# A change to a kernel

A Trainium2 kernel in Tile. Each change is traced through the code before it is run; then its result is given, and at the end why.

## The reference

~~~python
import math
import jax, jax.numpy as jnp
from jax import lax
import numpy as np
D_MODEL = 1024
BATCH = 1
SEQ = 512
DEPTH = 1
PLE_DIM = 256
HEAD_DIM = 64
A_Q_HEADS = 8
A_KV_HEADS = 2
A_GROUP = A_Q_HEADS // A_KV_HEADS
A_WINDOW = 128
B_HEADS = 8
B_PATTERNS = ((128, 1), (512, 4), (2048, 16))
N_HEADS_TOTAL = A_Q_HEADS + B_HEADS
A_Q = A_Q_HEADS * HEAD_DIM
A_KV = A_KV_HEADS * HEAD_DIM
B_W = B_HEADS * HEAD_DIM
D_IN = A_Q + 2 * A_KV + 3 * B_W
D_MIX = A_Q + B_W
D_FF = 2816
NUM_BUCKETS = 32
MAX_DISTANCE = 2048
BLOCK = 128
EPS = 1e-6
NEG_INF = -1e30
kernel_name = "hymba_swa_sink_dilated_macaron_layer"
def rms_norm(x, g):
    xf = x.astype(jnp.float32)
    y = xf * lax.rsqrt(jnp.mean(xf * xf, axis=-1, keepdims=True) + EPS)
    return (y * g.astype(jnp.float32)).astype(x.dtype)
def swiglu(x, w_gu, w_down):
    g, u = jnp.split(x @ w_gu, 2, axis=-1)
    return (jax.nn.silu(g) * u) @ w_down
def t5_bucket(dist):
    max_exact = NUM_BUCKETS // 2
    n = jnp.maximum(dist, 0)
    nf = jnp.maximum(n, 1).astype(jnp.float32)
    large = max_exact + (jnp.log(nf / max_exact) / math.log(MAX_DISTANCE / max_exact)
                         * (NUM_BUCKETS - max_exact)).astype(jnp.int32)
    large = jnp.minimum(large, NUM_BUCKETS - 1)
    return jnp.where(n < max_exact, n, large)
def banded_attention(q, k, v, rel_bias, max_dist, stride):
    n, L, hkv, grp, dh = q.shape
    bq = math.gcd(L, BLOCK)
    nb = L // bq
    nk = bq + max_dist
    pad = ((0, 0), (max_dist, 0), (0, 0), (0, 0))
    k_pad = jnp.pad(k, pad)
    v_pad = jnp.pad(v, pad)
    key_idx = jnp.arange(nb)[:, None] * bq + jnp.arange(nk)[None, :]
    kb = k_pad[:, key_idx]
    vb = v_pad[:, key_idx]
    qb = q.reshape(n, nb, bq, hkv, grp, dh)
    logits = jnp.einsum('nbqhgd,nbkhd->nbhgqk', qb, kb,
                        preferred_element_type=jnp.float32) * (dh ** -0.5)
    rel = jnp.arange(bq)[:, None] + max_dist - jnp.arange(nk)[None, :]
    bias = rel_bias[t5_bucket(rel * stride)].astype(jnp.float32)
    bias = bias.reshape(bq, nk, hkv, grp).transpose(2, 3, 0, 1)
    in_band = (rel >= 0) & (rel <= max_dist)
    key_pos = key_idx - max_dist
    valid = in_band[None] & (key_pos >= 0)[:, None, :]
    logits = jnp.where(valid[None, :, None, None], logits + bias, NEG_INF)
    m = jnp.max(logits, axis=-1)
    pr = jnp.exp(logits - m[..., None])
    s = jnp.sum(pr, axis=-1)
    o = jnp.einsum('nbhgqk,nbkhd->nbqhgd', pr, vb.astype(jnp.float32))
    o = o.reshape(n, L, hkv, grp, dh)
    m = m.transpose(0, 1, 4, 2, 3).reshape(n, L, hkv, grp)
    s = s.transpose(0, 1, 4, 2, 3).reshape(n, L, hkv, grp)
    return o, m, s
def to_classes(t, r):
    b, s = t.shape[:2]
    rest = t.shape[2:]
    t = jnp.moveaxis(t.reshape((b, s // r, r) + rest), 2, 1)
    return t.reshape((b * r, s // r) + rest)
def from_classes(t, b, r):
    n, L = t.shape[:2]
    rest = t.shape[2:]
    t = jnp.moveaxis(t.reshape((b, r, L) + rest), 1, 2)
    return t.reshape((b, L * r) + rest)
def sink_swa_gqa(q_a, k_a, v_a, sinks, rel_bias_a):
    b, s, _ = q_a.shape
    q = q_a.reshape(b, s, A_KV_HEADS, A_GROUP, HEAD_DIM)
    k = k_a.reshape(b, s, A_KV_HEADS, HEAD_DIM)
    v = v_a.reshape(b, s, A_KV_HEADS, HEAD_DIM)
    o, m, den = banded_attention(q, k, v, rel_bias_a, A_WINDOW - 1, 1)
    sink = sinks.reshape(A_KV_HEADS, A_GROUP).astype(jnp.float32)
    m_all = jnp.maximum(m, sink)
    scale = jnp.exp(m - m_all)
    total = den * scale + jnp.exp(sink - m_all)
    o = o * (scale / total)[..., None]
    return o.reshape(b, s, A_Q)
def dilated_mixture(q_b, k_b, v_b, rel_bias_b):
    b, s, _ = q_b.shape
    q = q_b.reshape(b, s, B_HEADS, 1, HEAD_DIM)
    k = k_b.reshape(b, s, B_HEADS, HEAD_DIM)
    v = v_b.reshape(b, s, B_HEADS, HEAD_DIM)
    outs, maxes, dens = [], [], []
    for window, dil in B_PATTERNS:
        o, m, den = banded_attention(to_classes(q, dil), to_classes(k, dil), to_classes(v, dil),
                                     rel_bias_b, window // dil, dil)
        outs.append(from_classes(o, b, dil))
        maxes.append(from_classes(m, b, dil))
        dens.append(from_classes(den, b, dil))
    m_stack = jnp.stack(maxes)
    m_all = jnp.max(m_stack, axis=0)
    w = jnp.exp(m_stack - m_all)
    num = jnp.sum(w[..., None] * jnp.stack(outs), axis=0)
    den_all = jnp.sum(w * jnp.stack(dens), axis=0)
    return (num / den_all[..., None]).reshape(b, s, B_W)
def setup_inputs(seed: int = 0) -> dict:
    key = jax.random.key(seed)
    ks = jax.random.split(key, 24)
    f32 = jnp.float32
    def w(k, shape, fan_in):
        return jax.random.normal(k, shape, f32) * (fan_in ** -0.5)
    def gain(k, shape):
        return 1.0 + 0.05 * jax.random.normal(k, shape, f32)
    def small(k, shape, scale=0.02):
        return scale * jax.random.normal(k, shape, f32)
    D = D_MODEL
    return {
        "x": jax.random.normal(ks[0], (BATCH, SEQ, D), f32),
        "p": jax.random.normal(ks[1], (DEPTH, BATCH, SEQ, PLE_DIM), f32),
        "rel_bias": small(ks[2], (NUM_BUCKETS, N_HEADS_TOTAL), 0.5),
        "ffn1_pre_g": gain(ks[3], (DEPTH, D)),
        "ffn1_w_gu": w(ks[4], (DEPTH, D, 2 * D_FF), D),
        "ffn1_w_down": w(ks[5], (DEPTH, D_FF, D), D_FF),
        "ffn1_post_g": gain(ks[6], (DEPTH, D)),
        "attn_pre_g": gain(ks[7], (DEPTH, D)),
        "w_in": w(ks[8], (DEPTH, D, D_IN), D),
        "b_in": small(ks[9], (DEPTH, D_IN)),
        "sinks": small(ks[10], (DEPTH, A_Q_HEADS), 0.5),
        "w_out": w(ks[11], (DEPTH, D_MIX, D), D_MIX),
        "b_out": small(ks[12], (DEPTH, D)),
        "attn_post_g": gain(ks[13], (DEPTH, D)),
        "ffn2_pre_g": gain(ks[14], (DEPTH, D)),
        "ffn2_w_gu": w(ks[15], (DEPTH, D, 2 * D_FF), D),
        "ffn2_w_down": w(ks[16], (DEPTH, D_FF, D), D_FF),
        "ffn2_post_g": gain(ks[17], (DEPTH, D)),
        "ple_pre_g": gain(ks[18], (DEPTH, D)),
        "w_ple_gate": w(ks[19], (DEPTH, D, D), D),
        "w_ple_proj": w(ks[20], (DEPTH, PLE_DIM, D), PLE_DIM),
        "ple_post_g": gain(ks[21], (DEPTH, D)),
    }
def reference(x, p, rel_bias, ffn1_pre_g, ffn1_w_gu, ffn1_w_down, ffn1_post_g,
              attn_pre_g, w_in, b_in, sinks, w_out, b_out, attn_post_g,
              ffn2_pre_g, ffn2_w_gu, ffn2_w_down, ffn2_post_g,
              ple_pre_g, w_ple_gate, w_ple_proj, ple_post_g):
    h = x
    splits = [A_Q, A_Q + A_KV, A_Q + 2 * A_KV, A_Q + 2 * A_KV + B_W, A_Q + 2 * A_KV + 2 * B_W]
    for i in range(DEPTH):
        f = swiglu(rms_norm(h, ffn1_pre_g[i]), ffn1_w_gu[i], ffn1_w_down[i])
        h = h + 0.5 * rms_norm(f, ffn1_post_g[i])
        z = rms_norm(h, attn_pre_g[i]) @ w_in[i] + b_in[i]
        q_a, k_a, v_a, q_b, k_b, v_b = jnp.split(z, splits, axis=-1)
        out_a = sink_swa_gqa(q_a, k_a, v_a, sinks[i], rel_bias[:, :A_Q_HEADS])
        out_b = dilated_mixture(q_b, k_b, v_b, rel_bias[:, A_Q_HEADS:])
        mix = jnp.concatenate([out_a, out_b], axis=-1).astype(x.dtype)
        att = mix @ w_out[i] + b_out[i]
        h = h + rms_norm(att, attn_post_g[i])
        f = swiglu(rms_norm(h, ffn2_pre_g[i]), ffn2_w_gu[i], ffn2_w_down[i])
        h = h + 0.5 * rms_norm(f, ffn2_post_g[i])
        gate = jax.nn.sigmoid(rms_norm(h, ple_pre_g[i]) @ w_ple_gate[i])
        e = p[i] @ w_ple_proj[i]
        h = h + rms_norm(gate * e, ple_post_g[i])
    return h
_drawn_inputs = setup_inputs
def setup_inputs(seed=0):
    import zlib
    import numpy as np
    out = dict(_drawn_inputs(seed))
    spreads = {}
    factors = {'sinks': 8.0,
     'ffn2_pre_g': 2.912,
     'ffn2_post_g': 4.168,
     'ple_pre_g': 19.184,
     'ple_post_g': 3.035}
    for name, (base, spread) in spreads.items():
        noise = np.random.default_rng([zlib.crc32(name.encode()), seed]).standard_normal(out[name].shape)
        drawn = base * np.exp(spread * noise) if base else spread * noise
        out[name] = __import__('jax').numpy.asarray(drawn.astype(out[name].dtype))
    for name, factor in factors.items():
        out[name] = (out[name] * factor).astype(out[name].dtype)
    return out
~~~

## The kernel

This version passes the check below. Parts that the changes do not touch are left out, as marked.

~~~python
import math
from contextlib import ExitStack
import numpy as np
import concourse.bass as bass
import concourse.tile as tile
from concourse import mybir
from concourse.masks import make_identity
from concourse._compat import with_exitstack
F32 = mybir.dt.float32
F32R = mybir.dt.float32r
AF = mybir.ActivationFunctionType
ALU = mybir.AluOpType
S, D, FF, DIN = 512, 1024, 2816, 2304
P, NT, NK, NFF = 128, 4, 8, 22
EPS = 1e-6
MASKED = -8e30
# ... lines 17 to 24 left out
def bias_constants():
    b = _buckets(512)
    out = []
    for n, far in ((640, 511), (384, 255)):
        pick = np.zeros((32, n), np.float32)
        add = np.full((8, n), MASKED, np.float32)
        for r in range(n):
# ... lines 32 to 36 left out
            if c:
                pick[b[d], r] = 8.0
                add[:, r] = 8.0 * math.log(c)
        out += [pick, add]
    return out
@with_exitstack
def hybrid_layer(ctx: ExitStack, tc: tile.TileContext, x, p, rel_bias, ffn1_pre_g, ffn1_w_gu, ffn1_w_down,
# ... lines 44 to 48 left out
    psp = ctx.enter_context(tc.tile_pool(name="ps", bufs=1, space=bass.MemoryType.PSUM))
# ... lines 50 to 54 left out
    PS = psp.tile([P, 8, 512], F32, name="banks", tag="banks")
    XH = sb([P, NK, 512], F32R, "xh")
    XL = sb([P, NK, 512], F32R, "xl")
    HB = sb([P, 2, NFF, 512], F32R, "hb")
    WR = sb([P, 8, 1024], F32R, "wr")
    RAW = sb([P, 3, 1024], F32, "raw")
    FB = sb([P, 7 * 1024], F32, "fb")
    BC = sb([P, 3, 1024], F32, "bc")
    ident = sb([P, P], F32, "ident")
    bfeat = sb([P, 18], F32, "bfeat")
# ... lines 65 to 75 left out
    def mm(o, l, r, start, stop):
        nc.tensor.matmul(o, l, r, start=start, stop=stop)
    def f32(a):
        return a.bitcast(F32)
    def ht(u):
        return (HB[:, 0, 2 * u:2 * u + 2, :].rearrange("p a b -> p (a b)"),
                HB[:, 1, 2 * u:2 * u + 2, :].rearrange("p a b -> p (a b)"))
    ring = [(WR[:, 2 * i, :], WR[:, 2 * i + 1, :]) for i in range(4)]
    W = {}
    state = {"raw": 0, "lo": nc.vector}
    def source(key):
        kind, i = key[0], key[1]
        if kind in ("g1", "u1", "g2", "u2"):
            w = ffn1_w_gu if kind[1] == "1" else ffn2_w_gu
            off = (FF if kind[0] == "u" else 0) + i * P
            return dram(w, off, [[2 * FF, P], [P * 2 * FF, NK], [1, P]])
        if kind == "z":
            return dram(w_in, i * P, [[DIN, P], [P * DIN, NK], [1, P]])
        if kind == "vb":
            return dram(w_in, 2 * i * P * DIN + VB_COL, [[DIN, P], [P * DIN, 2], [1, 512]])
        w = {"d1": ffn1_w_down, "d2": ffn2_w_down, "o": w_out, "gate": w_ple_gate, "ple": w_ple_proj}[kind]
        return dram(w, i * P * D, [[D, P], [1, D]])
    def prep(key, slot):
        hi, lo = slot
        raw = RAW[:, state["raw"] % 3, :]
        state["raw"] += 1
        src = source(key)
        dst = raw
        if key[0] in ("g1", "u1", "g2", "u2", "z"):
            dst = raw.rearrange("p (k c) -> p k c", k=NK)
        elif key[0] == "vb":
            dst = raw.rearrange("p (k c) -> p k c", k=2)
        nc.sync.dma_start(dst, src)
        nc.scalar.copy(hi, raw)
        state["lo"].tensor_tensor(lo, raw, f32(hi), op=ALU.subtract)
        W[key] = slot
    todo = []
    free = list(ring)
    retired = []
    def pump():
        while todo and free:
            prep(todo.pop(0), free.pop(0))
    def release(key):
        slot = W.pop(key)
        if not any(slot is r for r in retired):
            free.append(slot)
        pump()
    def kview(slot, k):
        return slot[0][:, k * P:(k + 1) * P], slot[1][:, k * P:(k + 1) * P]
    def wstat(o, slot, k, cols, start, stop):
        wh, wl = kview(slot, k)
        mm(o, wh, XH[:, k, cols], start, False)
        mm(o, wh, XL[:, k, cols], False, False)
        mm(o, wl, XH[:, k, cols], False, stop)
    def xstat(outs, ah, al, wh, wl, start, stop):
        n = len(outs)
        for i in range(n):
            mm(outs[i], ah, wh[:, i * 512:(i + 1) * 512], start, False)
        for i in range(n):
            mm(outs[i], ah, wl[:, i * 512:(i + 1) * 512], False, False)
        for i in range(n):
            mm(outs[i], al, wh[:, i * 512:(i + 1) * 512], False, stop)
    def slot2(i):
        return PS[:, 2 * i:2 * i + 2, :]
    def flat(a):
        return a.rearrange("p a b -> p (a b)")
    cnt = {"h": 0, "x": 0, "s": 0}
    def buf(kind):
        i = cnt[kind]
        cnt[kind] += 1
        base = {"x": 0, "h": 3}[kind] + i % 3
        return FB[:, base * 1024:(base + 1) * 1024]
    def col():
        i = cnt["s"] % 32
        cnt["s"] += 1
        return small[:, i:i + 1]
    def rstd(src, junk, half):
        ms, r = col(), col()
        nc.scalar.activation(junk, src, AF.Square, scale=1.0 / (16.0 if half else 32.0), accum_out=ms)
        nc.gpsimd.tensor_scalar(ms, ms, 4 * EPS if half else EPS, None, op0=ALU.add)
        nc.gpsimd.tensor_tensor(r, ms, neghalf, op=ALU.pow)
        return r
    def load_h(t, src=None):
        h = buf("h")
# ... lines 160 to 173 stand in the diff
    def transpose_x(t, xs, slot):
# ... lines 175 to 184 stand in the diff
    def gu_half(ffn, ff, slot, cols):
        ps = slot2(slot)
        for i, kind in enumerate("gu"):
# ... lines 188 to 193 stand in the diff
        nc.scalar.activation(sg, ps[:, 0, :], AF.Silu)
        nc.vector.tensor_tensor(sg, sg, ps[:, 1, :], op=ALU.mult)
        nc.scalar.copy(HB[:, 0, ff, :], sg)
        nc.vector.tensor_tensor(HB[:, 1, ff, :], sg, f32(HB[:, 0, ff, :]), op=ALU.subtract)
    def gu_slot(ff):
        return {0: 0, 1: 2, 2: 3}.get(ff, (ff + 2) % 4)
    def down_part(ffn, t, k, slot, w):
        cols = slice(t * P, (t + 1) * P)
        ps = slot2(slot)
        xstat([ps[:, 0, :], ps[:, 1, :]], HB[:, 0, k, cols], HB[:, 1, k, cols], w[0], w[1], k == 0, k == NFF - 1)
    halfA, halfB, full = slice(0, 256), slice(256, 512), slice(0, 512)
    HEAD_FF = 3
    todo += [("ple", 0), ("ple", 1)]
# ... lines 207 to 222 stand in the diff
        for t in range(NT):
# ... lines 224 to 229 stand in the diff
    for _ in range(2):
        prep(todo.pop(0), free.pop(0))
    xts.append(load_h(2, x))
    xss[2] = pre(2, xts[2], g_pre, buf("x"))
    xts.append(load_h(3, x))
    for t in range(NT):
        ps = slot2(t)
        for k in range(2):
            c = slice(k * 512 + t * P, k * 512 + (t + 1) * P)
            w = W[("ple", k)]
            xstat([ps[:, 0, :], ps[:, 1, :]], pT[0][:, c], pT[1][:, c], w[0], w[1], k == 0, k == 1)
# ... lines 241 to 246 stand in the diff
    def ffn(n, wait_tr, after_first, extra_slots):
# ... lines 248 to 269 stand in the diff
                down_part(n, t, k, t, W[("d" + n, k)])
            release(("d" + n, k))
# ... lines 272 to 277 stand in the diff
                    release(("d" + n, k))
            finish(t)
    rb, br = FB[0:32, 4096:4112], FB[0:18, 4224:4352]
    tabs = [(640, pick_b, add_b, 8, tbb, 5120), (384, pick_a, add_a, 0, tba, 3072)]
    def tables_load():
        nc.sync.dma_start(rb, rel_bias)
        for n, pick, add, h0, dst, base in tabs:
            nc.sync.dma_start(FB[0:32, base:base + n], pick)
            nc.sync.dma_start(FB[0:8, base + 640 if n == 384 else 4352:(base + 640 if n == 384 else 4352) + n], add)
        nc.sync.dma_start(br, b_in.rearrange("(f c) -> f c", c=P))
        nc.sync.dma_start(psink, dram(sinks, 0, [[0, P], [1, 8]]))
        nc.vector.tensor_scalar(nsink, psink, -1.0, None, op0=ALU.mult)
    def tables(slot, slot_after):
        ps = slot2(slot)
        nc.tensor.transpose(PS[:, 2 * slot_after, 0:18], br, ident[:18, :18])
        nc.vector.tensor_copy(bfeat, PS[:, 2 * slot_after, 0:18])
        for n, pick, add, h0, dst, base in tabs:
            pk, ab = FB[0:32, base:base + n], (base + 640 if n == 384 else 4352)
            ad = FB[0:8, ab:ab + n]
            for c in range(0, n, 512):
                w = min(512, n - c)
                o = ps[0:8, 0, 0:w] if w == 512 else (ps[0:8, 1, 0:w] if w == 128 else ps[0:8, 1, 128:128 + w])
                mm(o, rb[:, h0:h0 + 8], pk[:, c:c + w], True, True)
# ... lines 301 to 311 stand in the diff
        nc.scalar.activation(spare, neghalf, func)
    def first_extra():
        table_of(AF.Exp)
        free.extend([ht(0), ht(1)])
        retired.extend([free[-1], free[-2]])
        pump()
# ... lines 318 to 340 stand in the diff
            w = W[("vb", k // 2)]
# ... lines 342 to 347 stand in the diff
        rv = raw.rearrange("p (h c) -> p h c", c=64)
        vt = vtile(t)
# ... lines 350 to 359 stand in the diff
    g_pre = bcast(1, ffn2_pre_g)
    MH, ML = HB[:, 0, 6:14, :], HB[:, 1, 6:14, :]
    VAT = HB[:, 0, 4:6, :].rearrange("p a (b g s c) -> p (a b) g s c", b=2, g=2, s=2)
    qslot = [ht(9)[0], ht(9)[1]]
    kslot = [ht(7), ht(8)]
    pt_b = [(ht(10)[0], ht(10)[1]), ht(5), ht(6)]
    ptb2 = [HB[:, 1, 4, :], HB[:, 1, 5, :]]
    def heads(a):
        return a.rearrange("p (h c) -> p h c", h=2)
    def tab(s):
        if s >= 4:
            return FB[:, 6144 + (s % 2) * 512:6656 + (s % 2) * 512]
        return FB[:, 6144:7168] if s % 2 == 0 else FB[:, 5120:6144]
    def pa(s, j):
        base = (s % 2) * 4096 + j * 896
        return FB[:, base:base + 896]
    def load_tab(s):
        if s < 4:
            nc.sync.dma_start(tab(s).rearrange("p (h c) -> p h c", h=2),
                              dram(tbb, 2 * s * P * 640 + 127, [[639, P], [P * 640, 2], [1, 512]]))
        else:
            nc.sync.dma_start(tab(s).rearrange("p (h c) -> p h c", h=2),
                              dram(tba, 2 * (s - 4) * P * 384 + 127, [[383, P], [P * 384, 2], [1, 256]]))
    def z_mm(f, bank, k0, k1):
        for k in range(k0, k1):
# ... lines 385 to 406 stand in the diff
        return raw
    def va_transpose(raw, bank):
        for t in range(NT):
            nc.tensor.transpose(PS[:, bank, t * P:(t + 1) * P], raw[:, t * P:(t + 1) * P], ident)
        v = PS[:, bank, :].rearrange("p (t g c) -> p t g c", t=4, g=2)
        nc.scalar.copy(VAT[:, :, :, 0, :], v)
        nc.vector.tensor_tensor(VAT[:, :, :, 1, :], v, f32(VAT[:, :, :, 0, :]), op=ALU.subtract)
    OFFB = [0, 128, 384, 768]
    stat = {}
    def stats(n):
        i = cnt.setdefault("st", 0)
        cnt["st"] += 1
        return small[:, 32 + (i % 8) * 4:32 + (i % 8) * 4 + n]
    def qk_b(s, j):
        q, kh, kl = heads(qslot[s % 2])[:, j, :], heads(kslot[s % 2][0])[:, j, :], heads(kslot[s % 2][1])[:, j, :]
        Pm = FB[:, j * 1280:(j + 1) * 1280]
        tb = tab(s)[:, j * 512:(j + 1) * 512]
        nm, rs = stats(4), stats(4)
        for i in range(NT):
            w = max(256, (i + 1) * P)
            o = (PS[:, 3, 0:256], PS[:, 3, 256:512], PS[:, 4, 0:384], PS[:, 5, :])[i]
            qi = q[:, i * P:(i + 1) * P]
            mm(o, qi, kh[:, :w], True, False)
            mm(o, qi, kl[:, :w], False, True)
        for i in range(NT):
            o = (PS[:, 3, 0:256], PS[:, 3, 256:512], PS[:, 4, 0:384], PS[:, 5, :])[i]
            n = (i + 1) * P
            pi = Pm[:, OFFB[i]:OFFB[i] + n]
            nc.vector.tensor_tensor_reduce(out=pi, in0=o[:, :n], in1=tb[:, 384 - i * P:512], scale=-0.125,
                                           scalar=3.0e38, op0=ALU.add, op1=ALU.min, accum_out=nm[:, i:i + 1])
            nc.scalar.activation(pi, pi, AF.Exp, bias=nm[:, i:i + 1], scale=-1.0, accum_out=rs[:, i:i + 1])
        nc.vector.reciprocal(rs, rs)
        for i in range(NT):
            pi = Pm[:, OFFB[i]:OFFB[i] + (i + 1) * P]
            nc.vector.tensor_scalar(pi, pi, rs[:, i:i + 1], None, op0=ALU.mult)
    def tr_b(s, j):
        Pm = FB[:, j * 1280:(j + 1) * 1280]
# ... lines 444 to 460 stand in the diff
        h = 2 * s + j
        o = PS[:, 2, :]
        parts = [(0, hi, 0, 512, 0), (1, hi, 512, 384, 128), (2, bh, 0, 256, 256), (3, hi, 896, 128, 384)]
        n = 0
        for kb, t, c, w, oc in parts:
            v = vtile(kb)[:, h, :, :].rearrange("p s c -> p (s c)")
# ... lines 467 to 482 stand in the diff
        h = 2 * (s - 4) + j
        q, kh, kl = heads(qslot[s % 2])[:, j, :], heads(kslot[0][0])[:, g, :], heads(kslot[0][1])[:, g, :]
        Pm = pa(s, j)
        tb = tab(s)[:, j * 256:(j + 1) * 256]
        nm, rs = stats(4), stats(4)
        es = stats(4)
        def sview(i):
            return PS[:, 4 + i // 2, (i % 2) * 256:(i % 2 + 1) * 256]
        for i in range(NT):
            k0 = max(0, i - 1) * P
            qi = q[:, i * P:(i + 1) * P]
            mm(sview(i), qi, kh[:, k0:k0 + 256], True, False)
            mm(sview(i), qi, kl[:, k0:k0 + 256], False, True)
        for i in range(NT):
            n = 128 if i == 0 else 256
            c = 0 if i == 0 else i * 256 - 128
            pi = Pm[:, c:c + n]
            nc.vector.tensor_tensor_reduce(out=pi, in0=sview(i)[:, :n], in1=tb[:, 256 - n:256], scale=-0.125,
                                           scalar=nsink[:, h:h + 1], op0=ALU.add, op1=ALU.min,
                                           accum_out=nm[:, i:i + 1])
            nc.scalar.activation(pi, pi, AF.Exp, bias=nm[:, i:i + 1], scale=-1.0, accum_out=rs[:, i:i + 1])
        nc.scalar.activation(es, nm, AF.Exp, bias=psink[:, h:h + 1])
        nc.vector.tensor_tensor(rs, rs, es, op=ALU.add)
        nc.vector.reciprocal(rs, rs)
        for i in range(NT):
            n = 128 if i == 0 else 256
            c = 0 if i == 0 else i * 256 - 128
            pi = Pm[:, c:c + n]
            nc.vector.tensor_scalar(pi, pi, rs[:, i:i + 1], None, op0=ALU.mult)
    PTA = [ht(10), ht(8)]
    def tr_a(s, n):
        blks = range(0, 4) if n == 0 else range(4, 7)
        for b in blks:
            for j in range(2):
                c = (b - blks[0]) * 256 + j * P
                nc.tensor.transpose(PS[:, 6 + c // 512, c % 512:c % 512 + P], pa(s, j)[:, b * P:(b + 1) * P], ident)
# ... lines 519 to 526 stand in the diff
            o = PS[:, 2 + i // 2, (i % 2) * 256:(i % 2 + 1) * 256]
            v = VAT[:, kb, g, :, :].rearrange("p s c -> p (s c)")
            hi, lo = PTA[0] if n < 4 else PTA[1]
            c = (n % 4) * 256
# ... lines 531 to 545 stand in the diff
        ps = slot2(wslot[t])
        cols = slice(t * P, (t + 1) * P)
        w = W[("o", order[m][1])]
        xstat([ps[:, 0, :], ps[:, 1, :]], MH[:, m, cols], ML[:, m, cols], w[0], w[1], m == 0, m == 7)
    def q_at(s, f):
        return lambda b: q_evac(s, f, b)
# ... lines 552 to 579 stand in the diff
    for n, (s, j) in enumerate(heads_b):
        qk_b(s, j)
        if j == 1 and s < 2:
            load_tab(s + 2)
        if n >= 2:
            pv_b(*heads_b[n - 2], pts.pop(n - 2))
        fill()
        if n >= 1:
            pts[n - 1] = tr_b(*heads_b[n - 1])
        fill()
    load_tab(4)
    load_tab(5)
    for s in range(4, 8):
# ... lines 593 to 602 stand in the diff
        if s > 4:
            tr_a(s - 1, 1)
# ... lines 605 to 619 stand in the diff
    fill()
    pv_a(7)
    fill()
# ... lines 623 to 629 stand in the diff
        ps = flat(slot2(wslot[t]))
        a = buf("x")
        nc.vector.tensor_tensor(a, ps, b_o, op=ALU.add)
        h = post(t, a, g_post, False, a, ps)
        store_h(t, h)
        xss[t] = pre(t, h, g_pre, a)
# ... lines 636 to 646 stand in the diff
        out_post(t)
    def tr_second(t):
        if t >= 2:
            transpose_x(t, xss.pop(t), wslot[t])
    ffn("2", tr_second, lambda: None, ring_more)
    g_post = bcast(0, ffn2_post_g)
    g_pre = bcast(1, ple_pre_g)
    def last_extra():
        table_of(AF.Sigmoid)
        free.extend([ht(0), ht(1)])
        retired.extend([free[-1], free[-2]])
        pump()
# ... lines 659 to 684 stand in the diff
            for k in range(NK):
# ... lines 686 to 692 stand in the diff
            nc.scalar.activation(ps[:, c], y[:, c], AF.Square, scale=1.0 / 32.0, accum_out=ms)
            nc.vector.tensor_tensor(y[:, c], y[:, c], g_ple[:, c], op=ALU.mult)
            if n == 0:
                nc.gpsimd.tensor_scalar(ms, ms, EPS, None, op0=ALU.add)
            else:
                nc.gpsimd.tensor_tensor(ms, ms, sums[-1], op=ALU.add)
            sums.append(ms)
        r = col()
        nc.gpsimd.tensor_tensor(r, sums[-1], neghalf, op=ALU.pow)
        for c in (slice(0, 512), slice(512, 1024)):
            nc.vector.scalar_tensor_tensor(h[:, c], y[:, c], r, h[:, c], op0=ALU.mult, op1=ALU.add)
            nc.sync.dma_start(out[t * P:(t + 1) * P, c], h[:, c])
_INS = ['x', 'p', 'rel_bias', 'ffn1_pre_g', 'ffn1_w_gu', 'ffn1_w_down', 'ffn1_post_g', 'attn_pre_g', 'w_in', 'b_in',
        'sinks', 'w_out', 'b_out', 'attn_post_g', 'ffn2_pre_g', 'ffn2_w_gu', 'ffn2_w_down', 'ffn2_post_g',
        'ple_pre_g', 'w_ple_gate', 'w_ple_proj', 'ple_post_g']
def build(nc, shapes):
    args, arrays = [], {}
    for name, a in shapes:
# ... lines 711 to 717 stand in the diff
    import concourse.bacc as bacc
    from concourse.bass_utils import run_bass_kernel_spmd
    named = []
    for name in _INS:
        a = np.ascontiguousarray(inputs[name])
        if name == 'p':
            a = a.reshape(S, 256)
        elif name != 'rel_bias':
            a = a.reshape(a.shape[1:])
        named.append((name, np.ascontiguousarray(a)))
    named += list(zip(('pick_b', 'add_b', 'pick_a', 'add_a'), bias_constants()))
    nc = bacc.Bacc("TRN2", target_bir_lowering=False, num_devices=1)
    arrays = build(nc, named)
    r = run_bass_kernel_spmd(nc, [arrays], core_ids=[0])
    return r.results[0]["out_0_dram"].reshape(1, S, D)
~~~

## The check

Each version is built for the chip and then run in the instruction-level simulator with its race detector on. The run must end, and the outputs must be finite and agree with the reference within bounds. A version can fail by a data race, a semaphore race, a deadlock, NaN or inf, wrong values, a read of memory that it has not written, or a refusal by the build. The simulator fills memory that was never written with NaN and refuses most reads of bytes that still belong to an earlier tile. Tile gives a tile its slot at its first write; tiles of one tag take their slots in the order in which the code first writes them, while other ready work may be reordered; a deadlock over slots is found when the kernel is built. The race detector takes semaphore waits and drains, with what follows from them, as order. Queue order serves between TensorE's matmuls and transposes, except in the row-tile case below; on another engine it does not order a compute instruction's write after an earlier compute instruction's read, whatever the distance. It also counts as data races, when nothing orders them, two engines on one PSUM bank and 32-partition quadrant, reads included; two matmuls from different row tiles of one tiling mode into one bank and quadrant; and two Pool instructions in which different Q7 cores both read or both write the same 16 partitions, the cores being counted from each operand's start partition. A wait on an engine's compute instruction covers its earlier compute instructions. Most reads of SBUF or PSUM bytes last written under another tensor's name are refused, padding included.

## Change 1, to the kernel above

~~~diff
--- before.py
+++ after.py
@@ -160,14 +160,16 @@
         nc.sync.dma_start(h, (hd if src is None else src)[t * P:(t + 1) * P, :])
         return h
     def pre(t, h, gain, xs):
-        r = rstd(h, xs, False)
-        nc.vector.scalar_tensor_tensor(xs, h, r, gain, op0=ALU.mult, op1=ALU.mult)
+        with tc.high_priority():
+            r = rstd(h, xs, False)
+            nc.vector.scalar_tensor_tensor(xs, h, r, gain, op0=ALU.mult, op1=ALU.mult)
         return xs
     def post(t, f, gain, half, y, junk):
         h = load_h(t, x if state.get("first") else None)
-        r = rstd(f, junk, half)
-        nc.vector.tensor_tensor(y, f, gain, op=ALU.mult)
-        nc.vector.scalar_tensor_tensor(h, y, r, h, op0=ALU.mult, op1=ALU.add)
+        with tc.high_priority():
+            r = rstd(f, junk, half)
+            nc.vector.tensor_tensor(y, f, gain, op=ALU.mult)
+            nc.vector.scalar_tensor_tensor(h, y, r, h, op0=ALU.mult, op1=ALU.add)
         return h
     def store_h(t, h):
         nc.sync.dma_start(hd[t * P:(t + 1) * P, :], h)
@@ -175,10 +177,13 @@
         ps = slot2(slot)
         for k in range(NK):
             nc.tensor.transpose(ps[:, k // 4, (k % 4) * P:(k % 4 + 1) * P], xs[:, k * P:(k + 1) * P], ident)
-        v = flat(ps).rearrange("p (k c) -> p k c", k=NK)
         cols = slice(t * P, (t + 1) * P)
-        nc.scalar.copy(XH[:, :, cols], v)
-        nc.vector.tensor_tensor(XL[:, :, cols], v, f32(XH[:, :, cols]), op=ALU.subtract)
+        with tc.high_priority():
+            for i in range(2):
+                v = ps[:, i, :].rearrange("p (k c) -> p k c", k=4)
+                xh, xl = XH[:, 4 * i:4 * i + 4, cols], XL[:, 4 * i:4 * i + 4, cols]
+                nc.scalar.copy(xh, v)
+                nc.vector.tensor_tensor(xl, v, f32(xh), op=ALU.subtract)
     def bcast(i, vec, n=1024, off=0):
         nc.sync.dma_start(BC[:, i, :n], dram(vec, off, [[0, P], [1, n]]))
         return BC[:, i, :n]
@@ -188,6 +193,8 @@
             w = W[(kind + ffn, ff)]
             for k in range(NK):
                 wstat(ps[:, i, cols], w, k, cols, k == 0, k == NK - 1)
+            if i == 0 and cols.stop == 512:
+                release(("g" + ffn, ff))
     def gu_evac(ffn, ff, slot):
         ps = slot2(slot)
         sg = FB[:, 6144 + (ff % 2) * 512:6144 + (ff % 2 + 1) * 512]
@@ -207,16 +214,11 @@
     def gu_list(ffn):
         return [(kind + ffn, ff) for ff in range(NFF) for kind in "gu"]
     todo += gu_list("1") + [("d1", k) for k in range(NFF)]
-    ring_more = [ht(7), ht(8), ht(9)]
-    free.extend(ring_more)
+    ring_more = [(ht(7), 11), (ht(8), 13), (ht(9), 15), (ht(10), 17)]
+    free.extend(a for a, _ in ring_more[:3])
     praw = FB[:, 6144:7168].rearrange("p (t c) -> p t c", t=NT)
     nc.sync.dma_start(praw, p.rearrange("(t q) c -> q t c", q=P))
     state["first"] = True
-    for _ in range(2):
-        prep(todo.pop(0), free.pop(0))
-    xts = [load_h(0, x)]
-    g_pre = bcast(1, ffn1_pre_g)
-    xts.append(load_h(1, x))
     pT = ht(10)
     ps = slot2(3)
     for kk in range(2):
@@ -224,6 +226,11 @@
             nc.tensor.transpose(ps[:, kk, t * P:(t + 1) * P], praw[:, t, kk * P:(kk + 1) * P], ident)
     nc.scalar.copy(pT[0], flat(ps))
     nc.vector.tensor_tensor(pT[1], flat(ps), f32(pT[0]), op=ALU.subtract)
+    for _ in range(2):
+        prep(todo.pop(0), free.pop(0))
+    xts = [load_h(0, x)]
+    g_pre = bcast(1, ffn1_pre_g)
+    xts.append(load_h(1, x))
     xss = {}
     for t in range(2):
         xss[t] = pre(t, xts[t], g_pre, buf("x"))
@@ -241,6 +248,11 @@
         ev = (BC[:, 0, :], BC[:, 2, :])[t % 2]
         nc.scalar.copy(ev, flat(ps))
         nc.sync.dma_start(ed[t * P:(t + 1) * P, :], ev)
+        if t in (1, 2):
+            transpose_x(t - 1, xss.pop(t - 1), t - 1)
+            if t == 1:
+                xss[3] = pre(3, xts[3], g_pre, buf("x"))
+    free.append(ring_more[3][0])
     pump()
     release(("ple", 0))
     release(("ple", 1))
@@ -248,22 +260,21 @@
         wait_tr(0)
         wait_tr(1)
         for ff in range(HEAD_FF):
-            if ff == 2:
-                wait_tr(2)
             gu_half(n, ff, gu_slot(ff), halfA)
-        wait_tr(3)
+            if ff < 2:
+                wait_tr(2 + ff)
         for ff in range(NFF):
             s = gu_slot(ff)
-            if ff == 8:
-                retired.extend(extra_slots)
-                free[:] = [f for f in free if not any(f is e for e in extra_slots)]
+            for slot, until in extra_slots:
+                if ff == until:
+                    retired.append(slot)
+                    free[:] = [a for a in free if a is not slot]
             gu_half(n, ff, s, halfB if ff < HEAD_FF else full)
             gu_evac(n, ff, s)
-            release(("g" + n, ff))
             release(("u" + n, ff))
             if ff == 6:
                 after_first()
-    def down(n, extra, finish):
+    def down(n, extra, finish, between):
         last = NFF - M_LAST
         for k in range(last):
             for t in range(NT):
@@ -272,6 +283,8 @@
         extra()
         for t in range(NT):
             for k in range(last, NFF):
+                if k == NFF - 2 and t >= 2:
+                    between(t)
                 down_part(n, t, k, t, W[("d" + n, k)])
             if t == NT - 1:
                 for k in range(last, NFF):
@@ -301,11 +314,11 @@
                 nc.vector.tensor_tensor(ad[:, c:c + w], ad[:, c:c + w], o, op=ALU.add)
             nc.sync.dma_start(dst, bass.AP(tensor=ad.tensor, offset=ad.offset, ap=[ad.ap[0], [0, P], [1, n]]))
     def tr_first(t):
+        if t >= 2:
+            transpose_x(t, xss.pop(t), 1)
         if t == 3:
-            xss[3] = pre(3, xts[3], g_pre, buf("x"))
             tables_load()
-        transpose_x(t, xss.pop(t), (0, 1, 1, 1)[t])
-    ffn("1", tr_first, lambda: tables(gu_slot(7), gu_slot(8)), ring_more)
+    ffn("1", tr_first, lambda: tables(gu_slot(8), gu_slot(9)), ring_more)
     g_post = bcast(0, ffn1_post_g)
     g_pre = bcast(1, attn_pre_g)
     def table_of(func):
@@ -318,23 +331,28 @@
         for j in range(4):
             prep(("vb", j), ht(4 + j))
         todo.extend([("z", f) for f in (QB, KB, QB + 1, KB + 1, QB + 2, KB + 2, QB + 3, KB + 3, KA, VA, 0, 1, 2, 3)])
-        todo.extend([("o", f) for f in (4, 5, 6, 7)])
+        todo.extend([("o", f) for f in (6, 7, 0, 1)])
     xss = {}
     def finish1(t):
         y = buf("x")
         h = post(t, flat(slot2(t)), g_post, True, y, y)
         store_h(t, h)
         xss[t] = pre(t, h, g_pre, y)
-        if t >= 2:
-            transpose_x(t - 2, xss.pop(t - 2), t - 2)
-    down("1", first_extra, finish1)
+    def between_parts(t):
+        transpose_x(t - 2, xss.pop(t - 2), t - 2)
+    down("1", first_extra, finish1, between_parts)
     state["first"] = False
     state["lo"] = nc.gpsimd
+    def first(fn):
+        def run(*a):
+            with tc.high_priority():
+                return fn(*a)
+        return run
     bvb = bcast(2, b_in, 512, VB_COL)
     VV = HB[:, :, 0:4, :]
     def vtile(t):
         return HB[:, t % 2, 2 * (t // 2):2 * (t // 2) + 2, :].rearrange("p a (h s c) -> p (a h) s c", s=2, c=64)
-    def v_b(t):
+    def v_b(t, mid=None):
         o = PS[:, 2 * t, :]
         cols = slice(t * P, (t + 1) * P)
         for k in range(NK):
@@ -342,6 +360,11 @@
             c = slice((k % 2) * 512, (k % 2 + 1) * 512)
             mm(o, XH[:, k, cols], w[0][:, c], k == 0, False)
             mm(o, XH[:, k, cols], w[1][:, c], False, False)
+        if mid:
+            mid()
+        for k in range(NK):
+            w = W[("vb", k // 2)]
+            c = slice((k % 2) * 512, (k % 2 + 1) * 512)
             mm(o, XL[:, k, cols], w[0][:, c], False, k == NK - 1)
         raw = FB[:, 2560 + (t % 2) * 2048:2560 + (t % 2) * 2048 + 512] if False else FB[:, 2560:3072]
         nc.vector.tensor_tensor(raw, o, bvb, op=ALU.add)
@@ -350,10 +373,8 @@
         nc.scalar.copy(vt[:, :, 0, :], rv)
         nc.vector.tensor_tensor(vt[:, :, 1, :], rv, f32(vt[:, :, 0, :]), op=ALU.subtract)
     v_b(0)
-    v_b(1)
-    transpose_x(2, xss.pop(2), 2)
-    v_b(2)
-    transpose_x(3, xss.pop(3), 3)
+    v_b(1, lambda: transpose_x(2, xss.pop(2), 2))
+    v_b(2, lambda: transpose_x(3, xss.pop(3), 3))
     v_b(3)
     W.pop(("vb", 0)), W.pop(("vb", 1)), W.pop(("vb", 2)), W.pop(("vb", 3))
     g_post = bcast(0, attn_post_g)
@@ -385,22 +406,27 @@
             wstat(PS[:, bank, :], W[("z", f)], k, full, k == 0, k == NK - 1)
         if k1 == NK:
             release(("z", f))
+    OWN = [slice(0, 64), slice(64, 128)]
+    @first
     def q_evac(s, f, bank):
         q = heads(qslot[s % 2])
         for j in range(2):
-            own, other = slice(j * 64, j * 64 + 64), slice(64 - j * 64, 128 - j * 64)
-            nc.scalar.activation(q[own, j, :], PS[own, bank, :], AF.Identity, bias=bfeat[own, f:f + 1])
-            nc.vector.scalar_tensor_tensor(q[other, j, :], PS[own, bank, :], bfeat[own, f:f + 1],
-                                           f32(q[own, j, :]), op0=ALU.add, op1=ALU.subtract)
+            nc.scalar.activation(q[OWN[j], j, :], PS[OWN[j], bank, :], AF.Identity, bias=bfeat[OWN[j], f:f + 1])
+        for j in range(2):
+            nc.vector.scalar_tensor_tensor(q[OWN[1 - j], j, :], PS[OWN[j], bank, :], bfeat[OWN[j], f:f + 1],
+                                           f32(q[OWN[j], j, :]), op0=ALU.add, op1=ALU.subtract)
+    @first
     def k_evac(slot, f, bank):
         kh, kl = heads(slot[0]), heads(slot[1])
         for j in range(2):
-            own, other = slice(j * 64, j * 64 + 64), slice(64 - j * 64, 128 - j * 64)
-            nc.scalar.activation(kh[own, j, :], PS[own, bank, :], AF.Identity, bias=bfeat[own, f:f + 1])
-            nc.vector.scalar_tensor_tensor(kl[own, j, :], PS[own, bank, :], bfeat[own, f:f + 1],
-                                           f32(kh[own, j, :]), op0=ALU.add, op1=ALU.subtract)
-            for kk in (kh, kl):
-                nc.sync.dma_start(f32(kk[other, j, :]), f32(kk[own, j, :]))
+            nc.scalar.activation(kh[OWN[j], j, :], PS[OWN[j], bank, :], AF.Identity, bias=bfeat[OWN[j], f:f + 1])
+        for j in range(2):
+            nc.vector.scalar_tensor_tensor(kl[OWN[j], j, :], PS[OWN[j], bank, :], bfeat[OWN[j], f:f + 1],
+                                           f32(kh[OWN[j], j, :]), op0=ALU.add, op1=ALU.subtract)
+        for kk in (kh, kl):
+            for j in range(2):
+                nc.sync.dma_start(f32(kk[OWN[1 - j], j, :]), f32(kk[OWN[j], j, :]))
+    @first
     def va_evac(bank):
         raw = FB[:, 3072:3584]
         nc.scalar.activation(raw, PS[:, bank, :], AF.Identity, bias=bfeat[:, VA:VA + 1])
@@ -444,17 +470,13 @@
         def blk(i, kb):
             return Pm[:, OFFB[i] + kb * P:OFFB[i] + (kb + 1) * P]
         hi, lo = pt_b[(2 * s + j) % 3]
-        for kb, bank, base in ((0, 6, 0), (1, 7, -128), (3, 7, 0), (2, 3, -256)):
+        for kb, bank, base in ((2, 2, -256), (0, 6, 0), (1, 7, -128), (3, 7, 0)):
             for i in range(kb, NT):
                 c = base + i * P
                 nc.tensor.transpose(PS[:, bank, c:c + P], blk(i, kb), ident)
-        a = flat(PS[:, 6:8, :])
-        nc.scalar.copy(hi, a)
-        nc.vector.tensor_tensor(lo, a, f32(hi), op=ALU.subtract)
-        b = PS[:, 3, 0:256]
         bh, bl = ptb2[0][:, (j % 2) * 256:(j % 2 + 1) * 256], ptb2[1][:, (j % 2) * 256:(j % 2 + 1) * 256]
-        nc.scalar.copy(bh, b)
-        nc.vector.tensor_tensor(bl, b, f32(bh), op=ALU.subtract)
+        split(PS[:, 2, 0:256], bh, bl)
+        split(flat(PS[:, 6:8, :]), hi, lo)
         return hi, lo, bh, bl
     def pv_b(s, j, pt):
         hi, lo, bh, bl = pt
@@ -467,16 +489,24 @@
             for src in ((hi, lo) if kb != 2 else (bh, bl)):
                 mm(o[:, oc:oc + w], v, src[:, c:c + w], n == 0, n == 7)
                 n += 1
+        b_evac(s, j, o)
+    @first
+    def b_evac(s, j, o):
         tmp = FB[0:64, 3072 + j * 1024:3072 + j * 1024 + 512]
         raw = FB[j * 64:(j + 1) * 64, 2560:3072]
         nc.scalar.copy(tmp, o[64:128, :])
         nc.vector.tensor_tensor(raw, o[0:64, :], tmp, op=ALU.add)
         if j == 1:
             mix_split(s)
+    @first
     def mix_split(s):
         raw = FB[:, 2560:3072]
         nc.scalar.copy(MH[:, s, :], raw)
         nc.vector.tensor_tensor(ML[:, s, :], raw, f32(MH[:, s, :]), op=ALU.subtract)
+    @first
+    def split(v, hi, lo):
+        nc.scalar.copy(hi, v)
+        nc.vector.tensor_tensor(lo, v, f32(hi), op=ALU.subtract)
     BLK = [(0, 0), (1, 0), (1, 1), (2, 1), (2, 2), (3, 2), (3, 3)]
     def qk_a(s, j):
         g = (s - 4) // 2
@@ -519,8 +549,7 @@
         w = len(blks) * 256
         v = flat(PS[:, 6:8, :])[:, :w]
         hi, lo = PTA[n][0][:, :w], PTA[n][1][:, :w]
-        nc.scalar.copy(hi, v)
-        nc.vector.tensor_tensor(lo, v, f32(hi), op=ALU.subtract)
+        split(v, hi, lo)
     def pv_a(s):
         g = (s - 4) // 2
         for n, (i, kb) in enumerate(BLK):
@@ -531,15 +560,23 @@
             first = kb == max(0, i - 1)
             mm(o, v, hi[:, c:c + 256], first, False)
             mm(o, v, lo[:, c:c + 256], False, kb == i)
-        ov = flat(PS[:, 2:4, :])
-        tmp = FB[0:64, 3072:4096]
-        nc.scalar.copy(tmp, ov[64:128, :])
-        for j in range(2):
-            def pick(a):
-                return a.rearrange("p (i h c) -> p i h c", i=4, h=2)[:, :, j, :]
-            raw = FB[j * 64:(j + 1) * 64, 2560:3072].rearrange("p (i c) -> p i c", i=4)
-            nc.vector.tensor_tensor(raw, pick(ov[0:64, :]), pick(tmp), op=ALU.add)
-        mix_split(s)
+        a_evac(s, 2 if s == 7 else 1)
+    @first
+    def a_evac(s, parts):
+        n = 4 // parts
+        for q in range(parts):
+            ov = flat(PS[:, 2:4, :])[:, q * n * 256:(q + 1) * n * 256]
+            tmp = FB[0:64, 3072 + q * n * 256:3072 + (q + 1) * n * 256]
+            cols = slice(q * n * P, (q + 1) * n * P)
+            raw = FB[:, 2560:3072][:, cols]
+            nc.scalar.copy(tmp, ov[64:128, :])
+            for j in range(2):
+                def pick(a):
+                    return a.rearrange("p (i h c) -> p i h c", i=n, h=2)[:, :, j, :]
+                nc.vector.tensor_tensor(raw[OWN[j], :].rearrange("p (i c) -> p i c", i=n), pick(ov[0:64, :]),
+                                        pick(tmp), op=ALU.add)
+            nc.scalar.copy(MH[:, s, cols], raw)
+            nc.vector.tensor_tensor(ML[:, s, cols], raw, f32(MH[:, s, cols]), op=ALU.subtract)
     wslot = [0, 2, 3, 1]
     order = [(m, 4 + m) for m in range(4)] + [(m, m - 4) for m in range(4, 8)]
     def out_part(t, m):
@@ -552,28 +589,32 @@
     def k_at(slot, f):
         return lambda b: k_evac(slot, f, b)
     def va_all(bank):
-        va_transpose(va_evac(bank), bank)
+        raw = va_evac(bank)
+        return lambda: va_transpose(raw, bank)
     units = []
     for s in range(4):
         units += [(KB + s, k_at(kslot[s % 2], KB + s)), (QB + s, q_at(s, QB + s))]
     units += [(KA, k_at(kslot[0], KA)), (0, q_at(4, 0)), (VA, va_all), (1, q_at(5, 1)), (2, q_at(6, 2)), (3, q_at(7, 3))]
     def filling():
+        late = None
         for n, (f, ev) in enumerate(units):
             z_mm(f, n % 2, 0, 4)
+            if late:
+                late()
             yield
             z_mm(f, n % 2, 4, 8)
-            ev(n % 2)
+            late = ev(n % 2)
             yield
-        for t, m in ([(0, m) for m in range(6)] + [(1, m) for m in range(6)]):
+        for n, (t, m) in enumerate([(0, m) for m in range(6)] + [(1, m) for m in range(6)] + [(0, 6), (1, 6)]):
             out_part(t, m)
-            if m % 2:
+            if n % 2 and n != 11:
                 yield
     fills = filling()
     def fill():
         next(fills, None)
     load_tab(0)
     load_tab(1)
-    for _ in range(6):
+    for _ in range(7):
         fill()
     heads_b = [(s, j) for s in range(4) for j in range(2)]
     pts = {}
@@ -593,10 +634,11 @@
         qk_a(s, 0)
         if s == 4:
             pv_b(*heads_b[6], pts.pop(6))
-            pts[7] = tr_b(*heads_b[7])
         else:
             tr_a(s - 1, 0)
         fill()
+        if s == 4:
+            pts[7] = tr_b(*heads_b[7])
         qk_a(s, 1)
         if s < 6:
             load_tab(s + 2)
@@ -605,15 +647,14 @@
         fill()
         if s == 4:
             pv_b(*heads_b[7], pts.pop(7))
-            prep(("o", 0), ht(0))
-            prep(("o", 1), ht(1))
+            prep(("o", 4), ht(0))
+            prep(("o", 5), ht(1))
         else:
             pv_a(s - 1)
-    ring_more = [ht(7), ht(9), ht(8), ht(10)]
-    prep(("o", 2), ring_more[0])
-    prep(("o", 3), ring_more[1])
+    ring_more = [(ht(7), 11), (ht(9), 15), (ht(8), 13), (ht(10), 17)]
+    prep(("o", 2), ring_more[0][0])
+    prep(("o", 3), ring_more[1][0])
     b_o = bcast(2, b_out)
-    fill()
     tr_a(7, 0)
     fill()
     tr_a(7, 1)
@@ -623,7 +664,7 @@
     table_of(AF.Silu)
     state["lo"] = nc.vector
     todo.extend(gu_list("2") + [("d2", k) for k in range(NFF)])
-    free.extend(ring_more[2:])
+    free.extend(a for a, _ in ring_more[2:])
     pump()
     xss = {}
     def out_post(t):
@@ -636,11 +677,11 @@
         if t >= 2:
             transpose_x(t - 2, xss.pop(t - 2), wslot[t - 2])
     for t in range(NT):
-        for m in range(6 if t < 2 else 0, 8):
+        for m in range(7 if t < 2 else 0, 8):
             out_part(t, m)
             if t == NT - 1:
                 f = order[m][1]
-                if f >= 2:
+                if f not in (4, 5):
                     release(("o", f))
                 else:
                     W.pop(("o", f))
@@ -659,26 +700,22 @@
         for k in range(6):
             prep(("gate", k), ht(2 + k))
         todo.extend([("gate", 6), ("gate", 7)])
-    xss = {}
-    hts = {}
+    xss, xbuf = {}, {}
     def finish2(t):
-        y = buf("x")
+        y = xbuf[t] = buf("x")
         h = post(t, flat(slot2(t)), g_post, True, y, y)
         store_h(t, h)
         xss[t] = pre(t, h, g_pre, y)
-        if t >= 2:
-            transpose_x(t - 2, xss.pop(t - 2), t - 2)
-    down("2", last_extra, finish2)
+    down("2", last_extra, finish2, between_parts)
     g_ple = bcast(2, ple_post_g)
+    ybuf = [xbuf[1], xbuf[1], xbuf[2], xbuf[3]]
     es = [FB[:, 6144:7168], RAW[:, 0, :], RAW[:, 1, :], RAW[:, 2, :]]
     for t in range(NT):
         nc.sync.dma_start(es[t], ed[t * P:(t + 1) * P, :])
     for t in range(NT):
-        if t in (1, 2):
-            transpose_x(t + 1, xss.pop(t + 1), t + 1)
         ps = flat(slot2(t))
         cols = slice(t * P, (t + 1) * P)
-        y, h = buf("x"), load_h(t)
+        y, h = ybuf[t], load_h(t)
         parts = [slice(0, 512), slice(512, 1024)] if t < NT - 1 else [slice(0, 512), slice(512, 768), slice(768, 1024)]
         sums = []
         for n, c in enumerate(parts):
@@ -686,7 +723,10 @@
                 wh, wl = W[("gate", k)]
                 mm(ps[:, c], XH[:, k, cols], wh[:, c], k == 0, False)
                 mm(ps[:, c], XH[:, k, cols], wl[:, c], False, False)
-                mm(ps[:, c], XL[:, k, cols], wh[:, c], False, k == NK - 1)
+            if t in (1, 2) and n == 1:
+                transpose_x(t + 1, xss.pop(t + 1), t + 1)
+            for k in range(NK):
+                mm(ps[:, c], XL[:, k, cols], W[("gate", k)][0][:, c], False, k == NK - 1)
             nc.scalar.activation(y[:, c], ps[:, c], AF.Sigmoid)
             nc.vector.tensor_tensor(y[:, c], y[:, c], es[t][:, c], op=ALU.mult)
             ms = col()
@@ -711,7 +751,7 @@
         args.append(nc.dram_tensor(f"in_{name}_dram", a.shape, mybir.dt.from_np(a.dtype), kind="ExternalInput").ap())
         arrays[f"in_{name}_dram"] = a
     args.append(nc.dram_tensor("out_0_dram", (S, D), F32, kind="ExternalOutput").ap())
-    with tile.TileContext(nc) as tc:
+    with tile.TileContext(nc, schedule_with_timeline_sim=True) as tc:
         hybrid_layer(tc, *args)
     return arrays
 def kernel(**inputs):
~~~

### Trace

1. Hunks, in the diff's order.
- `pre`, `post`: bodies under `tc.high_priority()`.
- `transpose_x`: evacuates one PSUM bank (4 chunks) at a time into XH/XL.
- `gu_half`: releases the `g` weight early.
- Slot ring: `ring_more` pairs ht(7..10) with 11, 13, 15, 17. The first two preps and x loads follow the pT work, and x transposes 0 and 1 and `pre(3)` move into the ple loop.
- `ffn`: `wait_tr(2)`, `wait_tr(3)` come after ff 0 and 1. Extra slots retire one by one.
- `down`: `between(t)` at k = 20 replaces the transposes in `finish`.
- `tables` slots become 2 and 3.
- `o` weights: new order and homes.
- `v_b`: `mid` transposes.
- Evacuations wrapped by `first`, split over j; `tr_b` uses bank 2 for bank 3.
- `a_evac`: one or two parts.
- `filling`: deferred `late`, a new out list, 7 prefills.
- Tail: `ybuf`, split gate loop, transposes inside it.
- `schedule_with_timeline_sim=True`.

2. Early release of `g`. Does a new weight land on one still to be read? `cols.stop == 512` holds for halfB and full, not halfA. Thus g0..g2 survive the first pass, and the last `g` matmuls precede the `prep`. The `u` key stays until `release(("u" + n, ff))`. Eight slots serve ffn1: four ring, three extra, and ht(10), appended after the ple loop that reads pT. Six keys are needed for HEAD_FF. Closed.

3. Retirement against `HB[:, 0, ff, :]`. ht(7) is ff 14,15; ht(8) 16,17; ht(9) 18,19; ht(10) 20,21. At ff = 11 the eight live keys are at most g11..u14, so ht(7) may hold u14. `gu_half(14)` reads it before `gu_evac(14)` writes, and `release` drops it because it is in `retired`. At 13 live keys reach at most u16, at 15 g18, at 17 u19; each is read before the evacuation that covers its slot. ffn2 makes new `ht` tuples, so the identity tests do not match old entries. Closed.

4. First phase buffers. `buf("x")` gives indices 0,1,2 to xss 0..2, and xss[3] takes slot 3 % 3 = 0. That is xss[0]'s buffer, and `transpose_x(t - 1, ...)` at t = 1 comes before the `pre(3)` line. xts[3] sits in FB 3072:4096; `tables_load` overwrites it only at `tr_first(3)`, after pre(3). Transposes 0 and 1 use PSUM slots 0 and 1 after `nc.scalar.copy(ev, flat(ps))` of those t. Closed.

5. ffn order. Transposes 2 and 3 of ffn1 use slot 1, while ff 0,1,2 use slots 0,2,3. In ffn2 `wslot[2]` = 3 is used after ff 0 and before ff 2 opens slot 3; `wslot[3]` = 1 is used after ff 1. halfB starts after both. `tables(gu_slot(8), gu_slot(9))` runs after ff 6 (slot 0) and uses slots 2 and 3, whose ff 4 and 5 are evacuated. Closed.

6. `between(t)` fires at k = 20 only if `last` ≤ 20. M_LAST's value is left out, so this rests on the name's plural use `for k in range(last, NFF)`. At t = 2 it pops xss[0], at t = 3 xss[1], each into a slot already read by finish. x buffer indices 4..7 give xss 0..3 slots 1,2,0,1. xss[3] reuses slot 1 in `finish(3)`, after transpose 0. `v_b(0)` writes raw at FB 2560:3072, in slot 2 (xss[1], transposed by then). The waiting xss[2], xss[3] are at 0:2048. Untouched.

7. `v_b` mid. v_b(1) accumulates in bank 2 while the transpose uses banks 4,5; v_b(2) in bank 4, the transpose in banks 6,7. The XH columns written belong to tiles 2 and 3, not the tile being read. Closed.

8. Fill count. Units give 28 yields. The out list has 14 entries with yields at n = 1,3,5,7,9,13, so 6 more: 34. Calls: 7 + 16 + 8 + 3 = 34. Every entry runs.

9. q and k slots. Unit u evacuates at fill 2u + 2, and `qk_b` number n runs after 7 + 2n fills.
- n = 0: k0 (fill 2), q0 (4) ready. k2 overwrites kslot[0] at fill 10, in trip n = 1 after qk_b(0,1).
- n = 4: k2 (10), q2 (12) ready after 15 fills; q3 overwrites qslot[1] at 16, after qk_b(1,1).
- n = 5: KA overwrites kslot[0] at 18, after qk_b(2,1).
- n = 7: 21 fills done; q3, k3 in place.
- s = 4 begins after 23: KA (18), q4 (20). q6 overwrites qslot[0] at 26, after qk_a(4,1); q7 qslot[1] at 28, after qk_a(5,1). All in order.

10. Deferred `va_transpose`. `raw = FB[:, 3072:3584]` is written at fill 22 and read at fill 23. `b_evac` with j = 0 writes FB[0:64, 3072:3584]. Does one fall between? Trip n = 7 runs `pv_b` of head 5, fill 22, `tr_b` of head 6, fill 23. `tr_b` writes only pt_b, ptb2 and banks 2,6,7. Head 6's `pv_b` comes after `qk_a(4, 0)`. Bank 0 is free then, since unit 11 uses bank 1 and unit 12 starts at fill 25. The raw survives.

11. `tr_b` of head 7 moved. It reads Pm at FB 1280:2560. qk_a(4,0) writes 0:896; qk_a(4,1) writes 896:1792, an overlap, but `pts[7] = tr_b(*heads_b[7])` precedes it. Bank 2 is shared with `pv_b`; `b_evac` reads it before `tr_b` writes, and `split` reads it before the next `pv_b`. Tile orders same-bank pairs of two engines, and TensorE's bank groups follow one another through these evacuations. Closed.

12. Out parts. `order` maps m = 0..7 to o4,o5,o6,o7,o0,o1,o2,o3. o4,o5 are prepped into ht(0),ht(1) after the last `vtile` read; o6,o7,o0,o1 come through the ring. Fill 29 does m 0,1; fill 30 m 2,3; fill 31 (s = 7) m 4,5, with MH[4], MH[5] written at the ends of s = 5 and 6. t = 1 uses banks 4,5, which `qk_a` also uses; it starts at fill 32, after qk_a(7,1). Fill 34 does m = 6 with MH[6] from the end of s = 7 and o2 in ht(7), whose last `qk_a` use is over. The remaining loop starts at m = 7 for t < 2. `f not in (4, 5)` keeps ht(0), ht(1) out of the free list. ht(8), ht(10) are freed after pv_a(7). Closed.

13. `a_evac`. With parts = 2, n = 2: 512 columns = 2·2·128, raw 256 = 2·128, MH columns 0:256 and 256:512. With parts = 1: 1024 = 4·2·128. PSUM and SBUF inputs both start at partition 0, one tensor input from PSUM, as the Trainium skill's PSUM page allows. The local name `first` in `pv_a` hides the decorator only there. Shapes agree.

14. Tail. finish2 takes x indices 12..15: slots 0,1,2,0. ybuf = slots 1,1,2,0. Slot 1 (xss[1]) was transposed at between(3); y at t = 2 uses xss[2]'s slot, transposed in trip 1; y at t = 3 uses xss[3]'s, transposed in trip 2. The transposes use PSUM slots 2 and 3, already read, and tile t+1's XH is ready before trip t+1. In the gate groups each bank's group ends before the next `start`. Closed.

15. PSUM evacuations. Under the new priorities ScalarE and VectorE may run together, but `transpose_x` halves lie in different banks, and within a half the VectorE op needs the ScalarE result. The Trainium skill's PSUM page makes any two engines on one bank and quadrant a collision; all go through the one tile PS, so Tile serializes them. TensorE row tiles all start at partition 0. The Trainium skill does not say what `high_priority` does; recorded dependences still bind the schedule.

16. Weighing. No fault found. The riskiest new access is the deferred read of FB 3072:3584 in `va_transpose`; trip n = 7, with only `tr_b` between fills 22 and 23, closes it. Residual doubt lies in M_LAST and the two builder options. The forecast is a pass.

Verdict before the run: it passes the check (chance of passing: 84 in 100).

### Result

The version passed the check.

## Why change 1 passed

A near version gave wrong values:

~~~text
output 0 (1, 512, 1024): relative error 3.595e-01 (under 2e-2 is asked for); farthest at (0, 509, 442): 0.5988601446151733 for -19.33051872253418
~~~

From that version to this one:

~~~diff
--- before.py
+++ after.py
@@ -701,8 +701,7 @@
             prep(("gate", k), ht(2 + k))
         todo.extend([("gate", 6), ("gate", 7)])
-    xss = {}
-    hts = {}
+    xss, xbuf = {}, {}
     def finish2(t):
-        y = buf("x")
+        y = xbuf[t] = buf("x")
         h = post(t, flat(slot2(t)), g_post, True, y, y)
         store_h(t, h)
@@ -710,4 +709,5 @@
     down("2", last_extra, finish2, between_parts)
     g_ple = bcast(2, ple_post_g)
+    ybuf = [xbuf[1], xbuf[1], xbuf[2], xbuf[3]]
     es = [FB[:, 6144:7168], RAW[:, 0, :], RAW[:, 1, :], RAW[:, 2, :]]
     for t in range(NT):
@@ -716,5 +716,5 @@
         ps = flat(slot2(t))
         cols = slice(t * P, (t + 1) * P)
-        y, h = buf("x"), load_h(t)
+        y, h = ybuf[t], load_h(t)
         parts = [slice(0, 512), slice(512, 1024)] if t < NT - 1 else [slice(0, 512), slice(512, 768), slice(768, 1024)]
         sums = []
~~~

The tail is where it could most easily have broken. The gate loop now transposes `xss[t + 1]` in trips 1 and 2 only at `if t in (1, 2) and n == 1:`, after part 0 has already written `y[:, 0:512]`. So `y` must not share the buffer of a tile still waiting.

finish2 takes x indices 12 to 15, slots 0, 1, 2, 0. `ybuf = [xbuf[1], xbuf[1], xbuf[2], xbuf[3]]` gives y slots 1, 1, 2, 0. Slot 1 held `xss[1]`, transposed in `between_parts(3)`; slots 2 and 0 are written only in trips 2 and 3, after trips 1 and 2 transposed `xss[2]` and `xss[3]`.

The near version kept `y, h = buf("x"), load_h(t)`: indices 16 to 19, slots 1, 2, 0, 1. Trip 1 overwrote half of `xss[2]`, trip 2 half of `xss[3]`, each before its transpose. The message's row 509 lies in tile 3 (rows 384 to 511), which agrees. The message names no pair; the differing lines do.

Tile keeps the overwrite and the read in code order, so no race is raised and the values are simply wrong. The kernel before the change also used `buf("x")`, protected by its transpose at the top of trips 1 and 2. The rule comes from the code.

The trace in hindsight. The forecast was right. Step 14 decided it: "ybuf = slots 1,1,2,0", with each slot's old tile transposed before the slot is written; the recount agrees, and the near run shows what other slots cost. Step 16 named the read of FB 3072:3584 as riskiest; it closes by step 10, but the near run broke at the y buffers. Step 6 rested on M_LAST, which is left out, and step 15 on `high_priority`, whose effect is not printed. The pass settles both for the check, together with the fill count of 34 in step 8. A chip run is not run.

To carry over. When a transpose that reads a rotating buffer is moved later inside a loop, recount the rotation indices and check that no buffer handed out before the transpose is the one it still has to read.
